# Hybrid attention layer: projections, biased softmax, gating, output projection, residual layer norm

A Trainium2 kernel in Tile, and a series of changes to it. Each change is traced through the code, then its result is given.

The fp32 operands of the projections, gates and output projection are split into an F32R high half (ScalarE copy) and a low half (VectorE subtraction), and each product there is three TensorE matmuls accumulated in PSUM. The q, k, v and some gate columns come from Strassen blocks whose results go to DRAM; a loop of 136 steps then runs scores, softmax, transposes and values for 32 heads of four query blocks. Each step also draws matmuls from the generator `fillers()`, which computes the remaining gate columns and half of the output projection. `later` queues work for the `close` of a step, and `held` keeps VectorE work that `behind_min` releases at the third and fourth of every four steps from step 3 on. The loop stands inside `tc.manual_schedule`, so TensorE, VectorE, ScalarE and the sync queue follow the traced order, while Tile supplies semaphores and slots.

## The inputs

The reference program's inputs, by name, type and shape:

~~~text
x: float32 [1, 512, 2048]
w_in: float32 [1, 2048, 8192]
w_out: float32 [1, 2048, 2048]
t5_bias: float32 [32, 16]
na_rpb: float32 [1, 16, 15, 31]
ln_gain: float32 [1, 2048]
ln_bias: float32 [1, 2048]
~~~

## The kernel

This version passes the check below. Parts that the changes do not touch are left out, as marked.

~~~python
import numpy as np
import concourse.bass as bass
import concourse.tile as tile
from concourse import mybir
F32 = mybir.dt.float32
F32R = mybir.dt.float32r
BF16 = mybir.dt.bfloat16
AF = mybir.ActivationFunctionType
ALU = mybir.AluOpType
D = 2048
S = 512
H = 16
KT = D // 128
PAIRS = 8
RPB = 15 * 31
PADB = 16
RPBW = 16 * RPB + 2 * PADB
ALPHA = 2.0 ** 0.25
EPS = 1e-5
BIG = 1e30
ROW = 1024
WARM = 6
HALF = 256
PROLOGUE = 10
def _buckets(rel):
    half, exact = 16, 8
    n = np.abs(rel)
    large = exact + (np.log(np.maximum(n, 1) / exact) / np.log(1024 / exact) * (half - exact)).astype(np.int64)
    large = np.minimum(large, half - 1)
    return (rel > 0).astype(np.int64) * half + np.where(n < exact, n, large)
def _bucket_rows():
    delta = np.arange(-511, 512)
    n = np.abs(delta)
    mult = (n <= 64) * 1.0 + (n <= 256) * (n % 4 == 0) + (n % 16 == 0)
    rows = np.zeros((33, ROW), np.float32)
    rows[_buckets(delta), np.arange(1023)] = -1.0
    with np.errstate(divide="ignore"):
        rows[32, :1023] = np.where(mult > 0, -np.log(mult), BIG)
    return rows
def _col_masks():
    m = np.full((3, 16, 48), BIG, np.float32)
    for cq in range(16):
        for v, (q0, k0, w) in enumerate(((0, 0, 24), (16, 8, 32), (48, 40, 24))):
            lo = min(max(q0 + cq - 8, 0), 48)
            for j in range(w):
                if lo <= k0 + j < lo + 16:
                    m[v, cq, j] = 0.0
    return np.ascontiguousarray(np.repeat(m.transpose(1, 0, 2), 8, axis=0))
def _view(t, offset, dims):
    return bass.AP(tensor=t.tensor, offset=t.offset + offset, ap=dims)
BLOCKS = (("k", 0), ("q", 0), ("v", 0), ("k", 1), ("q", 1), ("v", 1))
ORDER = [(m % 2, m // 2) for m in range(2 * PAIRS)]
EARLY, MID = 4, 4
AWAKE = 9
BIAS = ((0, 24), (192, 32), (448, 24))
BW = 640
def hybrid_layer(tc, xT, xn, w_in, w_early, w_mid, w_gate, w_out, t5x, brow, rpb, cmask, eye, gain, lbias, out):
    nc = tc.nc
    from contextlib import ExitStack
    with ExitStack() as ctx:
        const = ctx.enter_context(tc.tile_pool(name="const", bufs=1))
        arena = ctx.enter_context(tc.tile_pool(name="arena", bufs=1))
        small = ctx.enter_context(tc.tile_pool(name="small", bufs=4))
        dram = ctx.enter_context(tc.tile_pool(name="dram", bufs=1, space=bass.MemoryType.DRAM))
        pacc = ctx.enter_context(tc.tile_pool(name="pacc", bufs=4, space=bass.MemoryType.PSUM))
        pss = ctx.enter_context(tc.tile_pool(name="pss", bufs=2, space=bass.MemoryType.PSUM))
        pst = ctx.enter_context(tc.tile_pool(name="pst", bufs=2, space=bass.MemoryType.PSUM))
        def f(ap):
            return ap.bitcast(F32)
        def split(raw, hi, lo):
            nc.scalar.activation(hi, raw, AF.Copy)
            nc.vector.tensor_tensor(lo, raw, f(hi), ALU.subtract)
        sizes = {"x": 1024, "s": 2048, "c": 1024, "n": 512, "r": 1024, "h": 1024, "t": 1024, "b": 1152, "u": 1024}
        def slot(tag, dtype=F32, name=None):
            return arena.tile([128, sizes[tag[0]]], dtype, name=name or tag, tag=tag)
        class Ring:
            def __init__(self, *tags):
                self.tags, self.n = tags, 0
            def next(self, name, dtype=F32):
                tag = self.tags[self.n % len(self.tags)]
                self.n += 1
                return slot(tag, dtype, name)
        def bank(pool, name):
            tag = {id(pacc): "acc", id(pss): "sc", id(pst): "pt"}[id(pool)]
            return pool.tile([128, 512], F32, name=name, tag=tag)
        halves = Ring(*(f"h{i}" for i in range(6)))
        ring_b = Ring("b0", "b1")
        def load_split(ring, src, width=1024):
            raw = ring.next("wraw")[:, :width]
            nc.sync.dma_start(raw, src)
            h, l = halves.next("wh", F32R)[:, :width], halves.next("wl", F32R)[:, :width]
            split(raw, h, l)
            return h, l
        calm = arena.tile([128, 512], BF16, name="calm", tag="n0")
# ... lines 95 to 98 left out
        ident = const.tile([128, 128], F32, name="ident")
        eps = small.tile([128, 1], F32, name="eps", bufs=1)
        nc.vector.memset(eps, EPS)
        rows_d = dram.tile([H, 16, ROW], F32, name="rows_d")
        bias_d = dram.tile([H, 128, 560], F32, name="biasa_d"), dram.tile([H, 128, BW], F32, name="biasb_d")
        k_d = [dram.tile([PAIRS, 64, 2, 2, S], F32, name=f"k{g}_d") for g in range(2)]
        q_d = [dram.tile([PAIRS, 2, 128, S], F32, name=f"q{g}_d") for g in range(2)]
        sg_d = dram.tile([2 * PAIRS, 128, S], F32, name="sg_d")
        rc_d = dram.tile([2 * PAIRS, 8, 128], F32, name="rc_d")
        v_d = [dram.tile([PAIRS, 128, 4, 256], F32, name=f"v{g}_d") for g in range(2)]
# ... lines 109 to 115 left out
            def rows():
                for i in range(2):
                    ps = bank(pst, "pt")
                    nc.tensor.matmul(ps[0:16], t5, bt[0:33, 512 * i:512 * i + 512], start=True, stop=True)
                    nc.scalar.activation(row[0:16, 512 * i:512 * i + 512], ps[0:16], AF.Copy)
                for c in range(16):
                    nc.gpsimd.dma_start(rows_d[:, c], row[0:16, :ROW])
            return rows
        def prep_heads(h0):
            for h in range(h0, h0 + 4):
                bt = ring_b.next("bias")[:, :560]
                for r in range(8):
                    nc.gpsimd.dma_start(bt[16 * r:16 * r + 16],
                                        _view(rows_d, h * 16 * ROW + 463 - 64 * r, [[ROW - 1, 16], [1, 560]]))
                nc.gpsimd.dma_start(bias_d[0][h], bt)
        def prep_b(g):
            held = []
            def rows():
                b0 = slot("b0", F32, "rpbs")
                r = b0[:, :720].rearrange("p (d j) -> p d j", d=15)
                masks = b0[:, 720:864].rearrange("p (v j) -> p v j", v=3)
                held.extend((r, masks))
                nc.gpsimd.dma_start(masks, cmask)
                for c in range(16):
                    nc.gpsimd.dma_start(r[8 * c:8 * c + 8],
                                      _view(rpb, PADB + 8 * g * RPB - 1 + c * (RPBW - 1), [[RPB, 8], [31, 15], [1, 48]]))
            def table(v):
                r, masks = held
                w, o = BIAS[v][1], 16 if v == 0 else 8
                gt = slot("b1", F32, "gt")[:, :15 * w].rearrange("p (d j) -> p d j", d=15)
                nc.gpsimd.tensor_tensor(gt, masks[:, v:v + 1, 0:w].to_broadcast([128, 15, w]), r[:, :, o:o + w],
                                        ALU.subtract)
                held.append(gt.rearrange("p d j -> p (d j)"))
            def write(v):
                at, w = BIAS[v]
                for k in range(8):
                    nc.gpsimd.dma_start(_view(bias_d[1], (1024 * g + 16 * k) * BW + at, [[BW, 16], [128 * BW, 8], [1, 8 * w]]),
                                      held[2][:, w * (7 - k):w * (7 - k) + 8 * w])
                held.pop()
            def both(v):
                write(v - 1)
                table(v)
            return [rows, lambda: None, lambda: table(0), lambda: both(1), lambda: both(2), lambda: write(2)]
        X = [slot(f"x{k}", F32R, f"xk{k}").rearrange("p (s q) -> p s q", s=2) for k in range(KT)]
# ... lines 160 to 164 left out
        def operand(i, k):
            src, off = {1: (X, 0), 7: (X, HALF), 2: (X, 0), 4: (X, HALF), 5: (A5, 0), 6: (A6, 0), 3: (A3, 0)}[i]
            a = src[k + 8] if i in (2, 4) else src[k]
            return a[:, 0, off:off + HALF], a[:, 1, off:off + HALF]
        temps = Ring("t0", "t1", "t2", "t3")
        vst = Ring("t4", "t5", "u0")
        def store_v(g, ch, half, t, src):
            o = vst.next("vst", F32R).rearrange("p (h e) -> p h e", h=8)
            s = src.rearrange("p (h e) -> p h e", h=8)
            nc.scalar.activation(o[:, :, 0:64], s, AF.Copy)
            nc.vector.tensor_tensor(o[:, :, 64:128], s, f(o[:, :, 0:64]), ALU.subtract)
            for b in range(2):
                at = 4 * ch * 128 * 1024 + 64 * half * 1024 + 256 * (2 * t + b)
                nc.sync.dma_start(_view(v_d[g], at, [[1024, 64], [128 * 1024, 4], [1, 256]]),
                                  f(o.rearrange("p h e -> p (h e)")[64 * b:64 * b + 64]))
        def store_kq(kind, g, ch, half, b, src):
            o = vst.next("kst", F32R)
            hi, lo = o[:, 0:512], o[:, 512:1024]
# ... lines 183 to 188 left out
            for n in range(2):
                for i in range(2):
# ... lines 191 to 193 left out
                    else:
                        to = q_d[g][4 * ch + 2 * b + n][i].rearrange("c (b h q) -> c h b q", b=4, h=2)[:, half]
                        nc.sync.dma_start(to, f(o[:, i, n].rearrange("p (b q) -> p b q", b=4)))
        def turned_out(kind, two, b):
            pt = bank(pst, "pt")
            for n in range(2):
                o = pt[:, HALF * n:HALF * n + HALF]
                c = slice(256 * b + 128 * n, 256 * b + 128 * n + 128)
                for t in range(2):
                    if kind == "k":
                        to = o.rearrange("p (r b c) -> p b r c", r=4, b=4)[:, 2 * t:2 * t + 2]
                    else:
                        to = o[:, 128 * t:128 * t + 128]
                    nc.tensor.transpose(to, two[t][:, c], ident)
            return pt
        def silu(o, acc):
            nc.scalar.activation(o, acc, AF.Tanh, scale=0.5)
            nc.vector.scalar_tensor_tensor(o, o, 1.0, acc, op0=ALU.add, op1=ALU.mult)
        def plain_block(src):
# ... lines 213 to 215 left out
            width = 128 * EARLY
            def mms(n, k, w, j, c=slice(0, S)):
                h, l = X[k][:, 0, c], X[k][:, 1, c]
                m = slice(128 * j, 128 * j + 128)
                acc = accs[j][:, c]
                nc.tensor.matmul(acc, w[0][:, m], h, start=n == 0 and c.start == 0, stop=False)
                nc.tensor.matmul(acc, w[0][:, m], l, start=False, stop=False)
                nc.tensor.matmul(acc, w[1][:, m], h, start=False, stop=n == 15)
            raws, last = [], []
            for i in range(8):
                xr = slot(f"r{i}", F32, "xraw")[:, :1024].rearrange("p (s q) -> p s q", s=2)
                raws.append(xr)
                for s in range(2):
                    k, n = i + 8 * s, 2 * i + s
                    if n == 0:
# ... lines 231 to 233 left out
                        warm = small.tile([128, 1], F32, name="warm", bufs=1)
# ... lines 235 to 269 left out
        def combine(k, xr, sums):
            a11, a12 = (xr[:, s, :HALF] for s in range(2))
            c = sums.next("sums")[:, :768].rearrange("p (n q) -> p n q", n=3)
            c2 = late[k // 4][:, k % 4]
            nc.vector.tensor_tensor(c[:, 0:2], xr[:, 0].rearrange("p (n q) -> p n q", n=2), xr[:, :, HALF:], ALU.subtract)
            nc.vector.tensor_tensor(c[:, 2], a11, c[:, 1], ALU.subtract)
            nc.vector.tensor_tensor(c2, a12, c[:, 2], ALU.subtract)
            split(c[:, 1], A5[k][:, 0], A5[k][:, 1])
            split(c[:, 2], A6[k][:, 0], A6[k][:, 1])
            split(c[:, 0], X[k][:, 0, HALF:], X[k][:, 1, HALF:])
        late = [slot(f"t{2 + i}", F32, "late").rearrange("p (n q) -> p n q", n=4) for i in range(2)]
        sets = [("r0", "r1", "r2", "r3"), ("r4", "r5", "r6", "r7"), ("r8", "r9", "t6", "t7")]
        jobs, behind = [], {}
        def strassen_block(src, kind, g, hooks):
            base = len(jobs)
            units, tiles = (2, 1) if kind == "s" else (4, 2)
            def load(q, tags):
                def run():
                    for u in range(units):
                        raw = slot(tags[u], F32, "braw")
                        nc.sync.dma_start(raw, src[units * q + u])
                        raws[q].append(raw)
                return run
            raws = {q: [] for q in range(4)}
            def product(i, pool, q, other=None, onto=None):
                accs = [] if onto is None else onto
                first, skip = onto is None, onto is not None
                def add(u):
                    if other is not None:
                        nc.vector.tensor_tensor(raws[q][u], raws[q][u], raws[other][u], ALU.add)
                def high(u):
                    h = halves.next("wh", F32R)
                    nc.scalar.activation(h, raws[q][u], AF.Copy)
                    return h
                def low(u, h):
                    l = halves.next("wl", F32R)
                    nc.vector.tensor_tensor(l, raws[q][u], f(h), ALU.subtract)
                    return h, l
                def run(u, h, l):
                    if u == 0 and first:
                        accs.extend(bank(pool, "acc") for _ in range(tiles))
                    if kind == "s":
                        for kk in range(4):
                            k = 4 * u + kk
                            ah, al = operand(i, k)
                            for n in range(2):
                                c = slice(256 * kk + 128 * n, 256 * kk + 128 * n + 128)
                                o = accs[0][:, HALF * n:HALF * n + HALF]
                                nc.tensor.matmul(o, h[:, c], ah, start=first and k == 0 and n == 0, stop=False, skip_group_check=skip)
                                nc.tensor.matmul(o, h[:, c], al, start=False, stop=False, skip_group_check=skip)
                                nc.tensor.matmul(o, l[:, c], ah, start=False, stop=k == 7 and n == 1, skip_group_check=skip)
                    for t in range(2 if kind != "s" else 0):
                        for kk in range(2):
                            k = 2 * u + kk
                            ah, al = operand(i, k)
                            c = slice(512 * kk, 512 * kk + 512)
                            q = slice(128 * t, 128 * t + 128)
                            nc.tensor.matmul(accs[t], ah[:, q], h[:, c], start=first and k == 0, stop=False, skip_group_check=skip)
                            nc.tensor.matmul(accs[t], al[:, q], h[:, c], start=False, stop=False, skip_group_check=skip)
                            nc.tensor.matmul(accs[t], ah[:, q], l[:, c], start=False, stop=k == 7, skip_group_check=skip)
                    if u == units - 1:
                        next(hooks, lambda: None)()
                jobs.extend((lambda u=u: add(u), lambda u=u: high(u), lambda h, u=u: low(u, h),
                             lambda h, l, u=u: run(u, h, l)) for u in range(units))
                return accs
            def at(product_, u, fn):
                behind.setdefault(base + units * product_ + u, []).append(fn)
            def sub(o, x, y):
                nc.vector.tensor_tensor(o, x, y, ALU.subtract)
            made = {}
            def pair(name):
                if name not in made:
                    t = temps.next(name)
                    made[name] = [t[:, :512], t[:, 512:]]
                return made[name]
            p1 = product(1, pss, 0)
            p5 = product(5, pacc, 0, 1)
            p7 = product(7, pacc, 1, 3)
            p6 = product(6, pst, 0, 3)
            product(2, None, 2, onto=p1)
            product(3, None, 3, onto=p5)
            product(4, None, 0, 2, onto=p7)
            tags = list(sets)
            if kind == "s":
                for q, ahead, i, m in ((0, 6, 0, 0), (1, 5, 0, 2), (3, 3, 1, 0), (2, 0, 1, 2)):
                    behind.setdefault(base - ahead, []).append(load(q, tags[i][m:m + 2]))
            else:
                for q, ahead, i in ((0, 6, 0), (1, 4, 1), (3, 2, 2)):
                    behind.setdefault(base - ahead if base else -4, []).append(load(q, tags[i]))
                at(2, 2, load(2, tags[1]))
            def keep(t):
                nc.scalar.activation(pair("r1")[t], p1[t], AF.Copy)
            def combine_(t):
                r1, u3, w, c22 = (pair(n)[t] for n in ("r1", "u3", "w", "c22"))
                sub(w, r1, p6[t])
                nc.vector.tensor_tensor(u3, p7[t], w, ALU.add)
                sub(c22, p5[t], u3)
            def last(name, t):
                r1, w = pair("r1")[t], pair("w")[t]
                if name == "c11":
                    if kind in "kq":
                        nc.scalar.activation(pair("u3")[t], p1[t], AF.Copy)
                elif name == "c12":
                    sub(r1, p5[t], w)
                elif name == "c21":
                    nc.vector.tensor_tensor(w, p7[t], w, ALU.add)
            home = {"c22": "c22", "c11": "u3", "c12": "r1", "c21": "w"}
            for t in range(tiles):
                at(1, t, lambda t=t: keep(t))
                at(4, t, lambda t=t: combine_(t))
            outs = {}
            def turn_out(name, b):
                outs[name, b] = turned_out(kind, pair(home[name]), b)
            def put(name, ch, half, t):
                o = p1[t] if name == "c11" else pair(home[name])[t]
                if kind == "v":
                    store_v(g, ch, half, t, o)
                    return
                sg = vst.next("sg")[:, :512]
                silu(sg, o)
                for n in range(2):
                    nc.sync.dma_start(sg_d[EARLY + 2 * ch + n][:, HALF * half:HALF * half + HALF], sg[:, HALF * n:HALF * n + HALF])
            for t in range(tiles):
                for n, name, ch, half in ((4, "c22", 1, 1), (5, "c11", 0, 0), (6, "c12", 1, 0), (7, "c21", 0, 1)):
                    at(n, t, lambda t=t, name=name: last(name, t))
                    if kind not in "kq":
                        at(n, t + 1, lambda t=t, name=name, ch=ch, half=half: put(name, ch, half, t))
                        continue
                    at(n, t + 3, lambda t=t, name=name: turn_out(name, t))
                    at(n, t + 4, lambda t=t, name=name, ch=ch, half=half: store_kq(kind, g, ch, half, t, outs.pop((name, t))))
            sets[0], sets[2] = sets[2], sets[0]
        def run_blocks():
            ready = []
            for n in range(-4, len(jobs) + 8):
                if 0 <= n + 3 < len(jobs):
                    jobs[n + 3][0]()
                split_ = 0 <= n + 2 < len(jobs)
                if split_:
                    h = jobs[n + 2][1]()
# ... lines 409 to 423 left out
        with tc.manual_schedule(engines={mybir.EngineType.PE, mybir.EngineType.DVE, mybir.EngineType.Activation}):
            run_blocks()
        back = slot("s0", F32, "xback").rearrange("p (k q) -> p k q", k=8)
        for k in range(8):
            nc.sync.dma_start(back[:, k], xT[2 * k][:, HALF:])
            split(back[:, k], X[k][:, 0, HALF:], X[k][:, 1, HALF:])
        sg_out, sg_ring, rc_ring, y_ring = Ring("n6"), Ring("n8", "n9"), Ring("n10", "n11"), Ring("n5", "n7")
        stream = [w_gate[i] for i in range(2 * (2 * PAIRS - EARLY - MID))] + [w_out[8 * dc + u] for dc in range(4) for u in range(4)]
        raw_ring, raws, ready, lows_due = Ring("r8", "r9", "c0", "c1"), [], [], []
        step, tasks = [-PROLOGUE], {}
        held = []
        def later(k, fn, dve=False):
            tasks.setdefault(step[0] + k, []).append((fn, dve))
        def prepare():
            while lows_due:
                low = lows_due.pop(0)
                low()
                held[:] = [h for h in held if h[1] is not low]
            while stream and len(raws) < 4:
                raws.append(raw_ring.next("wraw"))
                nc.sync.dma_start(raws[-1], stream.pop(0))
            if not raws:
                return
            raw = raws.pop(0)
            h, l = halves.next("wh", F32R), halves.next("wl", F32R)
            ready.append((h, l))
            later(1, lambda: nc.scalar.activation(h, raw, AF.Copy))
            def low():
                if not done:
                    nc.vector.tensor_tensor(l, raw, f(h), ALU.subtract)
                    done.append(True)
            done = []
            lows_due.append(low)
            later(1 if step[0] % 4 else 2, low, 1)
        def next_weight():
            prepare()
            return ready.pop(0)
        s_ring, p_ring = Ring("n0", "n1"), Ring("n2", "n3", "n4")
        orders = "p (h b q) -> p b h q", "p (b h q) -> p b h q"
        def gate_unit(j):
            acc = bank(pacc, "acc")
            for u in range(2):
                wh, wl = next_weight()
                for n, (w, s) in enumerate(((wh, 0), (wh, 1), (wl, 0))):
                    for k in range(8):
                        nc.tensor.matmul(acc, w[:, k * 128:k * 128 + 128], X[8 * u + k][:, s],
                                         start=u == 0 and n == 0 and k == 0, stop=u == 1 and n == 2 and k == 7)
                        yield
            sg = sg_out.next("sgo")
            def second():
                nc.vector.scalar_tensor_tensor(sg, sg, 1.0, acc, op0=ALU.add, op1=ALU.mult)
                nc.gpsimd.dma_start(sg_d[j], sg)
            later(0, lambda: nc.scalar.activation(sg, acc, AF.Tanh, scale=0.5))
            later(1, second, 1)
        lows = []
        for i in range(2):
            ql = slot(f"t{4 * i + 3}", F32R, "ql").rearrange("p (a n) -> p a n", a=2)
            nc.gpsimd.memset(f(ql), 0.0)
            lows.append(ql)
        def load_kq(i):
            g, j = ORDER[i]
            t0 = 4 * (i % 2)
            kt = slot(f"t{t0}", F32R, "k").rearrange("p (a n) -> p a n", a=2)
            qt = slot(f"t{t0 + 1}", F32R, "q").rearrange("p (a n) -> p a n", a=2)
            ql = lows[i % 2]
            nc.sync.dma_start(f(kt.rearrange("p a n -> p (a n)")), k_d[g][j].rearrange("c s a q -> (c s) (a q)"))
            for a in range(2):
                nc.sync.dma_start(f(qt[:, a]), _view(q_d[g], (256 * j + 64 * a) * S, [[S, 64], [0, 2], [1, S]]))
            nc.sync.dma_start(f(ql[0:128:2]), q_d[g][j][1].rearrange("(a c) q -> c a q", a=2))
            loaded[i] = qt, ql, kt
        def load_v(i):
            g, j = ORDER[i]
            vv = slot(f"t{4 * (i % 2) + 2}", F32R, "vv").rearrange("p (b e) -> p b e", b=4)
            if g == 0:
                nc.sync.dma_start(f(vv.rearrange("p b e -> p (b e)")), v_d[g][j].rearrange("p b e -> p (b e)"))
            else:
                at = j * 128 * 1024
                for p0, c0, n, col, blk in ((0, 0, 4, 8, 0), (64, 0, 3, 0, 1), (64, 3, 1, 0, 0)):
                    nc.sync.dma_start(f(vv[p0:p0 + 64, c0:c0 + n].rearrange("p b e -> p (b e)")),
                                      _view(v_d[g], at + 1024 * col + 256 * blk,
                                            [[16 * 1024, 8], [1024, 8], [1, 256 * n]]))
            vs[i] = vv.rearrange("p b (h e) -> p b h e", h=2)
        def load_sg(i):
            sgs[i] = sg_ring.next("sg")
            nc.sync.dma_start(sgs[i], sg_d[i])
        def softmax(sc, bias, n, grp, i, col, to=0, p=None):
            s = s_ring.next("s")
            p = p_ring.next("p") if p is None else p
            mn = small.tile([128, 1], F32, name="mn", tag="mn")
            if col == 0:
                dens[i] = small.tile([128, 8], F32, name="den", tag="den")
# ... lines 515 to 520 left out
            def exponent():
                nc.scalar.activation(p[:, to:to + n].rearrange("p (b r c) -> p b r c", r=8, c=c),
                                     s[:, :n].rearrange(order, r=8, c=c), AF.Exp, bias=mn, scale=-1.0, accum_out=den)
            return p, exponent
        COLS = ((0, 24), (8, 32), (24, 32), (40, 24))
        loaded, vs, biases, probs, turned, dens, sgs, yt, rcs = {}, {}, {}, {}, {}, {}, {}, {}, {}
        def head(h):
            g, j = ORDER[h // 2]
            return g, h // 2, h % 2, 2 * j + h % 2
# ... lines 530 to 534 left out
        def load_bias(h):
            g, _, _, hg = head(h)
            bias = two[h % 2]
            n = BW if g else 560
            nc.sync.dma_start(bias[:, :n], bias_d[g][hg])
            biases[h] = bias
# ... lines 541 to 564 left out
        def turn(n):
            h, b = divmod(n, 4)
            p, nch = probs.pop(n)
            if b == 0:
                turned[h] = slot("s0", F32R, "th"), slot("s1", F32R, "tl")
            pt = bank(pst, "pt").rearrange("p (k q) -> p k q", k=4)
            for k in range(nch):
                nc.tensor.transpose(pt[:, k], p[:, k * 128:k * 128 + 128], ident)
            if head(h)[0] == 0:
                th, tl = (t.rearrange("p (k q) -> p k q", k=4)[:, :, 128 * b:128 * b + 128] for t in turned[h])
            else:
                th, tl = (t[:, 256 * b:256 * b + 256].rearrange("p (k q) -> p k q", k=2) for t in turned[h])
            nc.scalar.activation(th, pt[:, :nch], AF.Copy)
            nc.vector.tensor_tensor(tl, pt[:, :nch], f(th), ALU.subtract)
# ... lines 579 to 596 left out
        def share(i):
            turn8 = bank(pst, "pt")[0:8, 0:128]
            nc.tensor.transpose(turn8, dens[i], ident)
            rc = rc_ring.next("rc")
            def send():
                nc.scalar.activation(row, turn8, AF.Copy)
                nc.gpsimd.dma_start(rc_d[i], row)
                for a in range(2):
                    nc.gpsimd.dma_start(rc[64 * a:64 * a + 64], _view(rc_d, 1024 * i + 512 * a, [[0, 64], [1, 512]]))
                rcs[i] = rc
            later(0, send)
        def gate(i):
            yp = yt[i].rearrange(orders[1], b=4, h=2)
            nc.vector.tensor_tensor(yp, yp, sgs[i].rearrange(orders[0], b=4, h=2), ALU.mult)
        def gated(i):
            y = yt[i]
            t = slot(y_tags[i], F32R, "yk").rearrange("p (s q) -> p s q", s=2)
            yk.append(t)
            def divide():
                nc.vector.tensor_tensor(y, y, rcs[i], ALU.mult)
                later(0, high)
            def high():
                nc.scalar.activation(t[:, 0], y, AF.Copy, scale=0.5)
                hold(2, low)
            def low():
                nc.vector.scalar_tensor_tensor(t[:, 1], y, 0.5, f(t[:, 0]), op0=ALU.mult, op1=ALU.subtract)
                split_y.add(i)
            hold(2, divide)
        y_tags = [f"r{i}" for i in range(8)] + [f"x{i}" for i in range(6)] + ["x14", "x15"]
        yk, z, split_y = [], [], set()
        st = [small.tile([128, 4 + i // 3, 6], F32, name=f"st{i}", tag=f"st{i}", bufs=1) for i in range(4)]
        def out_load(ring, dc, u):
            return load_split(ring, w_out[dc * 8 + u])
        def out_mms(acc, t, u, wh, wl, first, last, part=slice(0, 512)):
            c = slice(t * 128, t * 128 + 128)
            for kk in range(2):
                k = 2 * u + kk
                assert k in split_y
                wk = slice(kk * 512 + part.start, kk * 512 + part.stop)
                for n, (s, w) in enumerate(((0, wh), (1, wh), (0, wl))):
                    nc.tensor.matmul(acc[:, part], yk[k][:, s, c], w[:, wk], start=first and kk == 0 and n == 0,
                                     stop=last and kk == 1 and n == 2)
                    yield
        def keep(t, to, acc):
            if t % 2:
                nc.vector.tensor_copy(to, acc)
            else:
                nc.scalar.activation(to, acc, AF.Copy)
        def out_first(dc):
            if dc % 2 == 0:
                for t in range(4):
                    z[t].append(slot(f"x{6 + 2 * t + dc // 2}", F32, f"z{t}").rearrange("p (s q) -> p s q", s=2))
            accs = []
            for u in range(4):
                wh, wl = next_weight()
                for t in range(4):
                    if u == 0:
                        accs.append(bank(pacc, "acc"))
                    yield from out_mms(accs[t], t, u, wh, wl, u == 0, u == 3)
                    if u == 3:
                        later(0, lambda t=t: keep(t, z[t][dc // 2][:, dc % 2], accs[t]))
        def fillers():
            for j in range(EARLY + MID, 2 * PAIRS):
                yield from gate_unit(j)
            z.extend([] for _ in range(4))
            for dc in range(4):
                yield from out_first(dc)
        tmp, row = (lambda t: (t[:, :512], t[0:8, 512:640]))(slot("u0", F32, "tmp"))
        filler = fillers()
        def fill(n):
            for _ in range(n):
                next(filler, None)
        def hold(rank, fn):
            held.insert(sum(r <= rank for r, _ in held), (rank, fn))
        def behind_min(n):
            for _ in range(min(n, len(held))):
                held.pop(0)[1]()
        def close():
            for fn, dve in tasks.pop(step[0], ()):
                if dve and 0 <= step[0] < 134:
                    hold(dve, fn)
                else:
                    fn()
            step[0] += 1
        load_kq(0)
        load_bias(0)
        load_v(0)
        engines = {mybir.EngineType.PE, mybir.EngineType.SP, mybir.EngineType.DVE, mybir.EngineType.Activation}
        with tc.manual_schedule(engines=engines):
            prepare()
            for _ in range(3):
                close()
            while step[0] < 0:
                fill(7)
                close()
            for n in range(136):
                b, i = n % 4, n // 8
                mixing = n % 4 == 2 and 6 <= n <= 130
                amount = ((5, 6, 4, 6) if n < 64 else (6, 7, 4, 6))[b]
                if b == 0 and n < 124:
                    load_bias(n // 4 + 1)
                if n % 8 == 0 and n < 120:
                    load_kq(i + 1)
                if n % 8 == 4 and n < 128:
                    if n < 120:
                        load_v(i + 1)
                    load_sg(i)
                exponent = scores(n) if n < 128 else None
                if mixing:
                    if exponent:
                        exponent()
                    behind_min(2)
                    fill(2)
                    mine, theirs, y, t = values(n // 4 - 1)
                    nc.scalar.activation(t, theirs, AF.Copy)
                    nc.vector.tensor_tensor(y, mine, t, ALU.add)
                    fill(amount - 2)
                else:
                    fill(2)
                if 2 <= n < 130:
                    turn(n - 2)
                if b == 3 or n >= 134:
                    behind_min(99 if n >= 134 else 2 if len(held) > 3 or held and held[0][0] == 1 else 1)
                if not mixing:
                    if exponent:
                        exponent()
                    fill(amount - 2)
                if n >= 8 and n % 8 == 0:
                    later(0, lambda i=i: nc.vector.reciprocal(dens[i - 1], dens[i - 1]))
                if n >= 8 and n % 8 == 1:
                    share(i - 1)
                if n >= 8 and n % 8 == 4:
                    later(0, lambda i=i: gate(i - 1), 4)
                if n % 8 == 1 and 2 <= i < 2 * PAIRS:
                    gated(i - 2)
                if n % 8 == 7 and i >= 2 * PAIRS - 1:
                    gated(i - 1)
                close()
            for n in (0, 400):
                fill(n)
                while tasks or held:
                    behind_min(99)
                    close()
        z = [[zt[i // 2][:, i % 2] for i in range(4)] for zt in z]
        gb, bb = [], []
        for tiles, src, first in ((gb, gain, 0), (bb, lbias, 6)):
            for i in range(4):
                t = slot(f"n{first + i}", F32, "gain")
                nc.sync.dma_start(t, _view(src, 512 * i, [[0, 128], [1, 512]]))
                tiles.append(t)
        xl = {}
        def load_x(i):
            for t in range(4):
                if t % 2 == 0:
                    two = slot(f"s{t // 2}", F32, "xl").rearrange("p (t q) -> p t q", t=2)
                xl[t, i] = two[:, t % 2]
                nc.sync.dma_start(xl[t, i], xn[128 * t:128 * t + 128, 1024 * i:1024 * i + 1024])
        def residual(dc, t):
            xs = xl[t, dc // 2][:, 512 * (dc % 2):512 * (dc % 2) + 512]
            nc.vector.scalar_tensor_tensor(z[t][dc], xs, ALPHA, z[t][dc], op0=ALU.mult, op1=ALU.add)
        def finish(dc, t, acc, part=slice(0, 512), n=None):
            nc.vector.tensor_tensor(z[t][dc][:, part], acc[:, part], z[t][dc][:, part], ALU.add)
            nc.vector.bn_stats(st[t][:, dc if n is None else n], z[t][dc][:, part])
        def norm(t):
            mv = small.tile([128, 2], F32, name="mv", tag="mv")
            rs = small.tile([128, 1], F32, name="rs", tag="rs")
            nm = small.tile([128, 1], F32, name="nm", tag="nm")
            def centre(i):
                zt = z[t][i]
                nc.vector.scalar_tensor_tensor(zt, zt, mv[:, 0:1], gb[i], op0=ALU.subtract, op1=ALU.mult)
            def rescale(i):
                zt = z[t][i]
                nc.vector.scalar_tensor_tensor(zt, zt, rs, bb[i], op0=ALU.mult, op1=ALU.add)
                nc.sync.dma_start(out[t * 128:t * 128 + 128, 512 * i:512 * i + 512], zt)
# ... lines 771 to 790 left out
        def shift_rows():
            raw, parts = slot("u0", F32, "lnraw"), slot("h0", F32R, "lnparts")
            for i, src in enumerate((gain, lbias)):
                nc.sync.dma_start(raw[:, 12 * i:12 * i + 12].rearrange("p (c j) -> p c j", c=3),
                                  _view(src, 0, [[4, 128], [512, 3], [1, 4]]))
            split(raw[:, :24], parts[:, :24], parts[:, 24:48])
            groups = slot("h1", F32R, "lnrows"), slot("h2", F32R, "lnrows")
            groups = groups[0][:, :512], groups[0][:, 512:], groups[1][:, :512]
            for r, at in enumerate((0, 24, 0, 12, 36)):
                for c in range(3):
                    nc.sync.dma_start(f(groups[c][r:r + 1]), f(parts[:, at + 4 * c:at + 4 * c + 4]))
            return groups
        def last_norm(rows):
            t = 3
            mv = small.tile([128, 2], F32, name="mv", tag="mv")
            rs = small.tile([128, 1], F32, name="rs", tag="rs")
            nm = small.tile([128, 1], F32, name="nm", tag="nm")
            nc.vector.bn_aggr(mv, st[t])
            nc.scalar.activation(rs, mv[:, 1:2], AF.Sqrt, bias=eps)
            def centre(i):
                zt = z[t][i]
                nc.vector.scalar_tensor_tensor(zt, zt, mv[:, 0:1], gb[i], op0=ALU.subtract, op1=ALU.mult)
            queues = [nc.sync, nc.scalar]
            def rescale(i, part, by):
                zt = z[t][i][:, part]
                nc.vector.scalar_tensor_tensor(zt, zt, rs, by, op0=ALU.mult, op1=ALU.add)
                queue = queues.pop(0)
                queues.append(queue)
                queue.dma_start(out[384:512, 512 * i + part.start:512 * i + part.stop], zt)
# ... lines 820 to 857 left out
        nms = small.tile([128, 8], F32R, name="nms", bufs=1)
# ... lines 859 to 892 left out
def _weights(w_in, w_out):
    w = w_in.reshape(KT, 128, 8192)
    def wide(m, c):
        a = m[:, :, c:c + 512].reshape(8, 2, 128, 512)
        return a.transpose(0, 2, 1, 3).reshape(8, 128, 1024)
    def narrow(c):
        a = w[:, :, c:c + 128].reshape(2, 8, 128, 128)
        return a.transpose(0, 2, 1, 3).reshape(2, 128, 1024)
    order = [i + 8 * s for i in range(8) for s in range(2)]
    gate = [4096 * g + 3072 + 128 * j for g, j in ORDER]
    early = np.concatenate([w[order][:, :, c:c + 128] for c in gate[:EARLY]], axis=2)
    blocks = []
    for kind, g in BLOCKS:
        c = 4096 * g + 1024 * "qkv".index(kind)
        half = [w[8 * i:8 * i + 8, :, c + 512 * j:c + 512 * j + 512].reshape(4, 2, 128, 512) for i in range(2) for j in range(2)]
        blocks.append(np.concatenate(half).transpose(0, 2, 1, 3).reshape(16, 128, 1024))
    wo = w_out.reshape(KT, 128, D)[[8 * g + j for g, j in ORDER]]
    mid = []
    for i in range(2):
        for j in range(2):
            a = np.concatenate([w[8 * i:8 * i + 8, :, c:c + 128] for c in gate[EARLY + 2 * j:EARLY + 2 * j + 2]], axis=2)
            mid.append(a.reshape(2, 4, 128, 256).transpose(0, 2, 1, 3).reshape(2, 128, 1024))
    return (np.concatenate(blocks), early, np.concatenate(mid), np.concatenate([narrow(c) for c in gate[EARLY + MID:]]),
            np.concatenate([wide(wo, 512 * i) for i in range(4)]))
def kernel(x, w_in, w_out, t5_bias, na_rpb, ln_gain, ln_bias):
    import concourse.bacc as _bacc
    from concourse.bass_utils import run_bass_kernel_spmd as _run
    x, w_in, w_out, t5_bias, na_rpb, ln_gain, ln_bias = (
        np.asarray(a) for a in (x, w_in, w_out, t5_bias, na_rpb, ln_gain, ln_bias))
    xs = x.reshape(8, 4, 16, D).transpose(1, 0, 2, 3).reshape(S, D)
    wi, we, wm, wg, wo = _weights(w_in[0], w_out[0])
    arrays = {
        "xT": np.ascontiguousarray(x.reshape(2, 4, 4, 16, D).transpose(0, 2, 1, 3, 4).reshape(S, D).T.reshape(2, 8, 128, S).transpose(1, 0, 2, 3)).reshape(KT, 128, S),
        "xn": np.ascontiguousarray(xs),
        "w_in": wi,
        "w_early": we,
        "w_mid": wm,
        "w_gate": wg,
        "w_out": wo,
        "t5x": np.concatenate([t5_bias, np.ones((1, H), np.float32)]),
        "brow": _bucket_rows(),
        "rpb": np.tile(np.pad(na_rpb.reshape(-1), PADB), (16, 1)),
        "cmask": _col_masks(),
        "eye": np.eye(128, dtype=np.float32),
        "gain": np.ascontiguousarray(ln_gain.reshape(1, D)),
        "lbias": np.ascontiguousarray(ln_bias.reshape(1, D)),
    }
    nc = _bacc.Bacc("TRN2", target_bir_lowering=False, num_devices=1, dynamic_dma_scratch_size=1024)
    arrays = {f"in_{n}": a for n, a in arrays.items()}
    aps = {n[3:]: nc.dram_tensor(n, a.shape, mybir.dt.from_np(a.dtype), kind="ExternalInput").ap()
           for n, a in arrays.items()}
    out = nc.dram_tensor("out_0", (S, D), F32, kind="ExternalOutput").ap()
    with tile.TileContext(nc, schedule_with_timeline_sim=True) as tc:
        hybrid_layer(tc, out=out, **aps)
    r = _run(nc, [arrays], core_ids=[0])
    got = r.results[0]["out_0"].reshape(4, 8, 16, D).transpose(1, 0, 2, 3)
    return np.ascontiguousarray(got).reshape(1, S, D)
~~~

## The check

Each version is built for the chip and then run in the instruction-level simulator with its race detector on. The run must end, and the outputs must be finite and agree with the reference within bounds. A version can fail by a data race (a PSUM bank conflict among them), a semaphore race, a deadlock, NaN or inf, wrong values, a read of memory that it has not written, or a refusal by the build. The simulator fills memory that was never written with NaN and refuses most reads of bytes that still belong to an earlier tile. Tile gives a tile its slot at its first write; tiles of one tag take their slots in the order in which the code first writes them, while other ready work may be reordered; a deadlock over slots is found when the kernel is built.

## Change 1, to the kernel above

~~~diff
--- before.py
+++ after.py
@@ -435,10 +435,6 @@
         def later(k, fn, dve=False):
             tasks.setdefault(step[0] + k, []).append((fn, dve))
         def prepare():
-            while lows_due:
-                low = lows_due.pop(0)
-                low()
-                held[:] = [h for h in held if h[1] is not low]
             while stream and len(raws) < 4:
                 raws.append(raw_ring.next("wraw"))
                 nc.sync.dma_start(raws[-1], stream.pop(0))
@@ -449,12 +445,14 @@
             ready.append((h, l))
             later(1, lambda: nc.scalar.activation(h, raw, AF.Copy))
             def low():
+                if low in held:
+                    held.remove(low)
                 if not done:
                     nc.vector.tensor_tensor(l, raw, f(h), ALU.subtract)
                     done.append(True)
             done = []
             lows_due.append(low)
-            later(1 if step[0] % 4 else 2, low, 1)
+            later(2, low, True)
         def next_weight():
             prepare()
             return ready.pop(0)
@@ -465,6 +463,8 @@
             for u in range(2):
                 wh, wl = next_weight()
                 for n, (w, s) in enumerate(((wh, 0), (wh, 1), (wl, 0))):
+                    if n == 2:
+                        lows_due.pop(0)()
                     for k in range(8):
                         nc.tensor.matmul(acc, w[:, k * 128:k * 128 + 128], X[8 * u + k][:, s],
                                          start=u == 0 and n == 0 and k == 0, stop=u == 1 and n == 2 and k == 7)
@@ -474,7 +474,7 @@
                 nc.vector.scalar_tensor_tensor(sg, sg, 1.0, acc, op0=ALU.add, op1=ALU.mult)
                 nc.gpsimd.dma_start(sg_d[j], sg)
             later(0, lambda: nc.scalar.activation(sg, acc, AF.Tanh, scale=0.5))
-            later(1, second, 1)
+            later(1, second, True)
         lows = []
         for i in range(2):
             ql = slot(f"t{4 * i + 3}", F32R, "ql").rearrange("p (a n) -> p a n", a=2)
@@ -487,8 +487,7 @@
             qt = slot(f"t{t0 + 1}", F32R, "q").rearrange("p (a n) -> p a n", a=2)
             ql = lows[i % 2]
             nc.sync.dma_start(f(kt.rearrange("p a n -> p (a n)")), k_d[g][j].rearrange("c s a q -> (c s) (a q)"))
-            for a in range(2):
-                nc.sync.dma_start(f(qt[:, a]), _view(q_d[g], (256 * j + 64 * a) * S, [[S, 64], [0, 2], [1, S]]))
+            nc.sync.dma_start(f(qt), _view(q_d[g], j * 256 * S, [[S, 64], [0, 2], [64 * S, 2], [1, S]]))
             nc.sync.dma_start(f(ql[0:128:2]), q_d[g][j][1].rearrange("(a c) q -> c a q", a=2))
             loaded[i] = qt, ql, kt
         def load_v(i):
@@ -617,11 +616,11 @@
                 later(0, high)
             def high():
                 nc.scalar.activation(t[:, 0], y, AF.Copy, scale=0.5)
-                hold(2, low)
+                held.insert(0, low)
             def low():
                 nc.vector.scalar_tensor_tensor(t[:, 1], y, 0.5, f(t[:, 0]), op0=ALU.mult, op1=ALU.subtract)
                 split_y.add(i)
-            hold(2, divide)
+            held.insert(0, divide)
         y_tags = [f"r{i}" for i in range(8)] + [f"x{i}" for i in range(6)] + ["x14", "x15"]
         yk, z, split_y = [], [], set()
         st = [small.tile([128, 4 + i // 3, 6], F32, name=f"st{i}", tag=f"st{i}", bufs=1) for i in range(4)]
@@ -646,15 +645,14 @@
             if dc % 2 == 0:
                 for t in range(4):
                     z[t].append(slot(f"x{6 + 2 * t + dc // 2}", F32, f"z{t}").rearrange("p (s q) -> p s q", s=2))
-            accs = []
+            accs = [bank(pacc, "acc") for _ in range(4)]
             for u in range(4):
                 wh, wl = next_weight()
+                lows_due.pop(0)()
                 for t in range(4):
-                    if u == 0:
-                        accs.append(bank(pacc, "acc"))
                     yield from out_mms(accs[t], t, u, wh, wl, u == 0, u == 3)
                     if u == 3:
-                        later(0, lambda t=t: keep(t, z[t][dc // 2][:, dc % 2], accs[t]))
+                        later(0, lambda t=t: keep(t, z[t][dc // 2][:, dc % 2], accs[t]), t % 2 == 1)
         def fillers():
             for j in range(EARLY + MID, 2 * PAIRS):
                 yield from gate_unit(j)
@@ -666,15 +664,13 @@
         def fill(n):
             for _ in range(n):
                 next(filler, None)
-        def hold(rank, fn):
-            held.insert(sum(r <= rank for r, _ in held), (rank, fn))
         def behind_min(n):
             for _ in range(min(n, len(held))):
-                held.pop(0)[1]()
+                held.pop(0)()
         def close():
             for fn, dve in tasks.pop(step[0], ()):
                 if dve and 0 <= step[0] < 134:
-                    hold(dve, fn)
+                    held.append(fn)
                 else:
                     fn()
             step[0] += 1
@@ -716,7 +712,7 @@
                 if 2 <= n < 130:
                     turn(n - 2)
                 if b == 3 or n >= 134:
-                    behind_min(99 if n >= 134 else 2 if len(held) > 3 or held and held[0][0] == 1 else 1)
+                    behind_min(99 if n >= 134 else 1 if len(held) < 4 else 2)
                 if not mixing:
                     if exponent:
                         exponent()
@@ -726,7 +722,7 @@
                 if n >= 8 and n % 8 == 1:
                     share(i - 1)
                 if n >= 8 and n % 8 == 4:
-                    later(0, lambda i=i: gate(i - 1), 4)
+                    later(0, lambda i=i: gate(i - 1), True)
                 if n % 8 == 1 and 2 <= i < 2 * PAIRS:
                     gated(i - 2)
                 if n % 8 == 7 and i >= 2 * PAIRS - 1:
~~~

The change holds the low-half splits, `second`, `gate` and odd-`t` `keep` calls in one unranked list, takes lows from `lows_due` at the point of use, allocates the four `acc` banks up front, and loads `qt` with one DMA. Two things are to be checked: whether every held `keep` and `second` is traced before the matmul that reuses its `acc` bank, and whether the single DMA fills `qt` as the pair did.

Each `next(filler, None)` traces one matmul: 49 before step 0, 21 per four steps, 23 from `n` = 64. Gate units take 384, each `out_first` 96. The last `second` runs at `n` = 66; its bank is wanted at 67. Matmul 481, in `n` = 80, queues the `keep` of `t` = 3, and `held` becomes the `keep`s of `t` = 1 and 3. At 81 `gated(8)` inserts `divide` in front. At 82 `divide` and the first `keep` run, then `high` inserts its `low`. At 83 three entries are held, so only that `low` runs.

Matmul 499, later in 83, first writes the new `accs[3]`. Three new banks and the old `accs[3]` fill the four slots. The remaining `keep` is traced at 86, behind the VectorE subtraction of `turn(82)` at 84, which needs transposes queued on TensorE behind matmul 499. The circle is closed.

Both forms of the `qt` load name row `256 * j + 64 * a` + c for partitions 2c and 2c + 1 of `qt[:, a]`.

Verdict: it deadlocks.

Result: the version deadlocked.

~~~text
DeadlockException: Deadlock detected!
Tile wraw_8790 (needed by I-8791, InstDMACopy from kernel.py::90) is waiting for a slot of tag 'b0' of pool 'arena' (bufs=1); all of that tag's slots are held by biases_4966.
Tile wraw_8820 (needed by I-8821, InstDMACopy from kernel.py::90) is waiting for a slot of tag 'b1' of pool 'arena' (bufs=1); all of that tag's slots are held by biases_4967.
Tile lnraw_8928 (needed by I-8930, InstDMACopy from kernel.py::790) is waiting for a slot of tag 'u0' of pool 'arena' (bufs=1); all of that tag's slots are held by tmp_4976.
Tile acc_7264 (needed by I-7357, InstMatmult from kernel.py::636) is waiting for a slot of tag 'acc' (without tag= or offset=, a tile's tag is its name) of pool 'pacc' (bufs=4); all of that tag's slots are held by acc_6789, acc_7261, acc_7262, acc_7263.
[cut]
~~~

## Change 2, to the kernel above

~~~diff
--- before.py
+++ after.py
@@ -436,9 +436,7 @@
             tasks.setdefault(step[0] + k, []).append((fn, dve))
         def prepare():
             while lows_due:
-                low = lows_due.pop(0)
-                low()
-                held[:] = [h for h in held if h[1] is not low]
+                lows_due.pop(0)()
             while stream and len(raws) < 4:
                 raws.append(raw_ring.next("wraw"))
                 nc.sync.dma_start(raws[-1], stream.pop(0))
@@ -449,12 +447,14 @@
             ready.append((h, l))
             later(1, lambda: nc.scalar.activation(h, raw, AF.Copy))
             def low():
+                if low in held:
+                    held.remove(low)
                 if not done:
                     nc.vector.tensor_tensor(l, raw, f(h), ALU.subtract)
                     done.append(True)
             done = []
             lows_due.append(low)
-            later(1 if step[0] % 4 else 2, low, 1)
+            later(2, low, True)
         def next_weight():
             prepare()
             return ready.pop(0)
@@ -465,6 +465,8 @@
             for u in range(2):
                 wh, wl = next_weight()
                 for n, (w, s) in enumerate(((wh, 0), (wh, 1), (wl, 0))):
+                    if n == 2:
+                        lows_due.pop(0)()
                     for k in range(8):
                         nc.tensor.matmul(acc, w[:, k * 128:k * 128 + 128], X[8 * u + k][:, s],
                                          start=u == 0 and n == 0 and k == 0, stop=u == 1 and n == 2 and k == 7)
@@ -474,7 +476,7 @@
                 nc.vector.scalar_tensor_tensor(sg, sg, 1.0, acc, op0=ALU.add, op1=ALU.mult)
                 nc.gpsimd.dma_start(sg_d[j], sg)
             later(0, lambda: nc.scalar.activation(sg, acc, AF.Tanh, scale=0.5))
-            later(1, second, 1)
+            later(1, second, True)
         lows = []
         for i in range(2):
             ql = slot(f"t{4 * i + 3}", F32R, "ql").rearrange("p (a n) -> p a n", a=2)
@@ -617,11 +619,11 @@
                 later(0, high)
             def high():
                 nc.scalar.activation(t[:, 0], y, AF.Copy, scale=0.5)
-                hold(2, low)
+                held.insert(0, low)
             def low():
                 nc.vector.scalar_tensor_tensor(t[:, 1], y, 0.5, f(t[:, 0]), op0=ALU.mult, op1=ALU.subtract)
                 split_y.add(i)
-            hold(2, divide)
+            held.insert(0, divide)
         y_tags = [f"r{i}" for i in range(8)] + [f"x{i}" for i in range(6)] + ["x14", "x15"]
         yk, z, split_y = [], [], set()
         st = [small.tile([128, 4 + i // 3, 6], F32, name=f"st{i}", tag=f"st{i}", bufs=1) for i in range(4)]
@@ -646,12 +648,10 @@
             if dc % 2 == 0:
                 for t in range(4):
                     z[t].append(slot(f"x{6 + 2 * t + dc // 2}", F32, f"z{t}").rearrange("p (s q) -> p s q", s=2))
-            accs = []
+            accs = [bank(pacc, "acc") for _ in range(4)]
             for u in range(4):
                 wh, wl = next_weight()
                 for t in range(4):
-                    if u == 0:
-                        accs.append(bank(pacc, "acc"))
                     yield from out_mms(accs[t], t, u, wh, wl, u == 0, u == 3)
                     if u == 3:
                         later(0, lambda t=t: keep(t, z[t][dc // 2][:, dc % 2], accs[t]))
@@ -666,15 +666,13 @@
         def fill(n):
             for _ in range(n):
                 next(filler, None)
-        def hold(rank, fn):
-            held.insert(sum(r <= rank for r, _ in held), (rank, fn))
         def behind_min(n):
             for _ in range(min(n, len(held))):
-                held.pop(0)[1]()
+                held.pop(0)()
         def close():
             for fn, dve in tasks.pop(step[0], ()):
                 if dve and 0 <= step[0] < 134:
-                    hold(dve, fn)
+                    held.append(fn)
                 else:
                     fn()
             step[0] += 1
@@ -716,7 +714,7 @@
                 if 2 <= n < 130:
                     turn(n - 2)
                 if b == 3 or n >= 134:
-                    behind_min(99 if n >= 134 else 2 if len(held) > 3 or held and held[0][0] == 1 else 1)
+                    behind_min(99 if n >= 134 else 1 if len(held) < 4 else 2)
                 if not mixing:
                     if exponent:
                         exponent()
@@ -726,7 +724,7 @@
                 if n >= 8 and n % 8 == 1:
                     share(i - 1)
                 if n >= 8 and n % 8 == 4:
-                    later(0, lambda i=i: gate(i - 1), 4)
+                    later(0, lambda i=i: gate(i - 1), True)
                 if n % 8 == 1 and 2 <= i < 2 * PAIRS:
                     gated(i - 2)
                 if n % 8 == 7 and i >= 2 * PAIRS - 1:
~~~

The change replaces the ranked `held` list with a plain one, makes `low` remove itself from it, pops `lows_due` in `gate_unit` at `n == 2` as well as in `prepare`, and allocates the four `accs` up front. Two things are to be checked: whether the `low` popped in `gate_unit` follows the activation that writes its `h`, and whether `gate` and `divide` update `y` before `high` reads it.

`next_weight` calls `prepare`, whose loop empties `lows_due`, so the `low` of the weight about to be returned has run by then; then one `low`, for the following weight, is appended. The pop at `n == 2` takes that newer entry, 16 matmuls after its `prepare`. The activation writing its `h` is due through `later(1, ...)` in the next step's `close`. No step in the gate phase fills more than 7 matmuls, so two steps cover at most 14, and the weight's 17th matmul lies after that `close`. `held.remove(low)` and `done` limit the split to one execution.

`gate(i)` enters `held` at the `close` of step 8i + 12; `gated(i)`, for i up to 13, inserts `divide` at 8i + 17. Step 8i + 14 runs two entries. The list with most ahead of its gate, at 20, is `second`, `low`, `gate`; matmul 161 removes the `low` at 21, and the other two run at 22. Elsewhere at most one entry precedes the gate. `gate(14)` runs at 126, before `gated(14)` at 127; `gate(15)` runs at 134, before `gated(15)` at 135. Since `divide` itself queues `high`, both updates precede the read.

Verdict: it passes the check.

Result: the version passed the check.

## Change 3, to the kernel above

~~~diff
--- before.py
+++ after.py
@@ -50,7 +50,7 @@
     return bass.AP(tensor=t.tensor, offset=t.offset + offset, ap=dims)
 BLOCKS = (("k", 0), ("q", 0), ("v", 0), ("k", 1), ("q", 1), ("v", 1))
 ORDER = [(m % 2, m // 2) for m in range(2 * PAIRS)]
-EARLY, MID = 4, 4
+EARLY, MID = 4, 6
 AWAKE = 9
 BIAS = ((0, 24), (192, 32), (448, 24))
 BW = 640
@@ -282,11 +282,12 @@
         jobs, behind = [], {}
         def strassen_block(src, kind, g, hooks):
             base = len(jobs)
-            units, tiles = (2, 1) if kind == "s" else (4, 2)
+            units, tiles = 4, 2
+            cols, wide = (128 * MID // 2, (512, HALF * (MID // 2 - 2))) if kind == "s" else (512, (512, 512))
             def load(q, tags):
                 def run():
                     for u in range(units):
-                        raw = slot(tags[u], F32, "braw")
+                        raw = slot(tags[u], F32, "braw")[:, :2 * cols]
                         nc.sync.dma_start(raw, src[units * q + u])
                         raws[q].append(raw)
                 return run
@@ -298,26 +299,27 @@
                     if other is not None:
                         nc.vector.tensor_tensor(raws[q][u], raws[q][u], raws[other][u], ALU.add)
                 def high(u):
-                    h = halves.next("wh", F32R)
+                    h = halves.next("wh", F32R)[:, :2 * cols]
                     nc.scalar.activation(h, raws[q][u], AF.Copy)
                     return h
                 def low(u, h):
-                    l = halves.next("wl", F32R)
+                    l = halves.next("wl", F32R)[:, :2 * cols]
                     nc.vector.tensor_tensor(l, raws[q][u], f(h), ALU.subtract)
                     return h, l
                 def run(u, h, l):
                     if u == 0 and first:
-                        accs.extend(bank(pool, "acc") for _ in range(tiles))
+                        accs.extend(bank(pool, "acc")[:, :n] for n in wide)
                     if kind == "s":
-                        for kk in range(4):
-                            k = 4 * u + kk
+                        for kk in range(2):
+                            k = 2 * u + kk
                             ah, al = operand(i, k)
-                            for n in range(2):
-                                c = slice(256 * kk + 128 * n, 256 * kk + 128 * n + 128)
-                                o = accs[0][:, HALF * n:HALF * n + HALF]
-                                nc.tensor.matmul(o, h[:, c], ah, start=first and k == 0 and n == 0, stop=False, skip_group_check=skip)
+                            for n in range(MID // 2):
+                                c = slice(cols * kk + 128 * n, cols * kk + 128 * n + 128)
+                                o = accs[n // 2][:, HALF * (n % 2):HALF * (n % 2) + HALF]
+                                nc.tensor.matmul(o, h[:, c], ah, start=first and k == 0 and n % 2 == 0, stop=False, skip_group_check=skip)
                                 nc.tensor.matmul(o, h[:, c], al, start=False, stop=False, skip_group_check=skip)
-                                nc.tensor.matmul(o, l[:, c], ah, start=False, stop=k == 7 and n == 1, skip_group_check=skip)
+                                nc.tensor.matmul(o, l[:, c], ah, start=False, stop=k == 7 and (n % 2 == 1 or n == MID // 2 - 1),
+                                                 skip_group_check=skip)
                     for t in range(2 if kind != "s" else 0):
                         for kk in range(2):
                             k = 2 * u + kk
@@ -340,7 +342,7 @@
             def pair(name):
                 if name not in made:
                     t = temps.next(name)
-                    made[name] = [t[:, :512], t[:, 512:]]
+                    made[name] = [t[:, :512], t[:, 512:512 + wide[1]]]
                 return made[name]
             p1 = product(1, pss, 0)
             p5 = product(5, pacc, 0, 1)
@@ -350,13 +352,9 @@
             product(3, None, 3, onto=p5)
             product(4, None, 0, 2, onto=p7)
             tags = list(sets)
-            if kind == "s":
-                for q, ahead, i, m in ((0, 6, 0, 0), (1, 5, 0, 2), (3, 3, 1, 0), (2, 0, 1, 2)):
-                    behind.setdefault(base - ahead, []).append(load(q, tags[i][m:m + 2]))
-            else:
-                for q, ahead, i in ((0, 6, 0), (1, 4, 1), (3, 2, 2)):
-                    behind.setdefault(base - ahead if base else -4, []).append(load(q, tags[i]))
-                at(2, 2, load(2, tags[1]))
+            for q, ahead, i in ((0, 6, 0), (1, 4, 1), (3, 2, 2)):
+                behind.setdefault(base - ahead if base else -4, []).append(load(q, tags[i]))
+            at(2, 2, load(2, tags[1]))
             def keep(t):
                 nc.scalar.activation(pair("r1")[t], p1[t], AF.Copy)
             def combine_(t):
@@ -385,10 +383,10 @@
                 if kind == "v":
                     store_v(g, ch, half, t, o)
                     return
-                sg = vst.next("sg")[:, :512]
+                sg = vst.next("sg")[:, :wide[t]]
                 silu(sg, o)
-                for n in range(2):
-                    nc.sync.dma_start(sg_d[EARLY + 2 * ch + n][:, HALF * half:HALF * half + HALF], sg[:, HALF * n:HALF * n + HALF])
+                for n in range(wide[t] // HALF):
+                    nc.sync.dma_start(sg_d[EARLY + MID // 2 * ch + 2 * t + n][:, HALF * half:HALF * half + HALF], sg[:, HALF * n:HALF * n + HALF])
             for t in range(tiles):
                 for n, name, ch, half in ((4, "c22", 1, 1), (5, "c11", 0, 0), (6, "c12", 1, 0), (7, "c21", 0, 1)):
                     at(n, t, lambda t=t, name=name: last(name, t))
@@ -692,7 +690,7 @@
             for n in range(136):
                 b, i = n % 4, n // 8
                 mixing = n % 4 == 2 and 6 <= n <= 130
-                amount = ((5, 6, 4, 6) if n < 64 else (6, 7, 4, 6))[b]
+                amount = ((3, 5, 3, 5) if n < 76 else (5, 6, 4, 6))[b]
                 if b == 0 and n < 124:
                     load_bias(n // 4 + 1)
                 if n % 8 == 0 and n < 120:
@@ -910,8 +908,9 @@
     mid = []
     for i in range(2):
         for j in range(2):
-            a = np.concatenate([w[8 * i:8 * i + 8, :, c:c + 128] for c in gate[EARLY + 2 * j:EARLY + 2 * j + 2]], axis=2)
-            mid.append(a.reshape(2, 4, 128, 256).transpose(0, 2, 1, 3).reshape(2, 128, 1024))
+            n = MID // 2
+            a = np.concatenate([w[8 * i:8 * i + 8, :, c:c + 128] for c in gate[EARLY + n * j:EARLY + n * j + n]], axis=2)
+            mid.append(a.reshape(4, 2, 128, 128 * n).transpose(0, 2, 1, 3).reshape(4, 128, 256 * n))
     return (np.concatenate(blocks), early, np.concatenate(mid), np.concatenate([narrow(c) for c in gate[EARLY + MID:]]),
             np.concatenate([wide(wo, 512 * i) for i in range(4)]))
 def kernel(x, w_in, w_out, t5_bias, na_rpb, ln_gain, ln_bias):
~~~

The change raises `MID` to 6, so the Strassen gate block uses four units and two accumulators, the second half as wide, repacks `w_mid` to match, and lowers the per-step fill amounts. Two things are to be checked: whether the `start` flags over three column groups clear each bank of `accs` only before its first product, and whether `split_y` holds each `k` before `out_mms` reaches it.

With `MID // 2` = 3, groups `n` = 0 and 1 fill the two halves of `accs[0]`, and `n` = 2 fills 256 columns of `accs[1]`. The flag `start=first and k == 0 and n % 2 == 0` is set once per bank, on the first matmul issued there. The Trainium skill's PSUM page says that such a matmul clears the written bits of the whole 2 KiB bank on the quadrants it writes, here all four. Group 1 comes after group 0, finds its bits clear and overwrites; every later matmul adds. Products 2, 3 and 4 pass `onto`, so `first` is false and they only add.

Six gate units take 288 matmuls: 49 before step 0, 16 per four steps up to `n` = 76, then 21. `out_first(0)` begins with matmul 289 in `n` = 59 and reaches `k` = 7 at matmul 364, in 77. `gated(7)` holds `divide` at 73 behind one weight `low`; `behind_min(2)` runs both at 74, `high` follows in that `close`, and the `low` adding 7 runs at 75. Smaller `k` were queued at least eight steps earlier, so the assertion holds.

Verdict: it passes the check.

Result: the version passed the check.

## Change 4, on top of change 3

~~~diff
--- before.py
+++ after.py
@@ -472,7 +472,7 @@
                 nc.vector.scalar_tensor_tensor(sg, sg, 1.0, acc, op0=ALU.add, op1=ALU.mult)
                 nc.gpsimd.dma_start(sg_d[j], sg)
             later(0, lambda: nc.scalar.activation(sg, acc, AF.Tanh, scale=0.5))
-            later(1, second, 1)
+            later(1, second, 3)
         lows = []
         for i in range(2):
             ql = slot(f"t{4 * i + 3}", F32R, "ql").rearrange("p (a n) -> p a n", a=2)
@@ -644,12 +644,12 @@
             if dc % 2 == 0:
                 for t in range(4):
                     z[t].append(slot(f"x{6 + 2 * t + dc // 2}", F32, f"z{t}").rearrange("p (s q) -> p s q", s=2))
-            accs = []
+            while any(r == 3 for r, _ in held):
+                held.pop([r for r, _ in held].index(3))[1]()
+            accs = [bank(pacc, "acc") for _ in range(4)]
             for u in range(4):
                 wh, wl = next_weight()
                 for t in range(4):
-                    if u == 0:
-                        accs.append(bank(pacc, "acc"))
                     yield from out_mms(accs[t], t, u, wh, wl, u == 0, u == 3)
                     if u == 3:
                         later(0, lambda t=t: keep(t, z[t][dc // 2][:, dc % 2], accs[t]))
@@ -714,7 +714,7 @@
                 if 2 <= n < 130:
                     turn(n - 2)
                 if b == 3 or n >= 134:
-                    behind_min(99 if n >= 134 else 2 if len(held) > 3 or held and held[0][0] == 1 else 1)
+                    behind_min(99 if n >= 134 else 1 if len(held) < 4 else 2)
                 if not mixing:
                     if exponent:
                         exponent()
~~~

The change gives `second` rank 3, runs all held rank-3 entries at the start of `out_first`, allocates the four `accs` there together, and bases the `behind_min` count on the length of `held` alone. Two things are to be checked: whether the last gate unit's `second` is traced before `out_first` writes the bank it reads, and whether `split_y` holds each `k` before `out_mms` uses `yk[k]`.

Matmul 289, last of `n` = 59, resumes the last gate unit, queues its `second` by `later(1, second, 3)` for the `close` of 60, and enters `out_first(0)` at once. The new `while` loop finds no rank 3 in `held`, because that `second` is still in `tasks`. The banks are first written at matmuls 289, 295, 301 and 307, in steps 59, 61, 63 and 64. Three slots are already free: the `second` calls of units 12, 13 and 14 ran at 30, 38 and 54. At the `close` of 60 `held` is a weight `low` (rank 1), `second` (3) and `gate` (4); `behind_min(2)` at 62 runs the first two. The fourth slot is therefore released ahead of matmul 307.

`out_mms` reaches `k` = 6 at matmul 361 and 7 at 364, both in 77. The `low` for 6 waits behind a weight split at 67 and runs at 70. `gated(7)` queues `divide` at 73 behind one weight `low`; both run at 74, `high` follows in `close`, and one entry runs at 75, which adds 7. Entries 0 to 5 are in `split_y` by 59, when the phase begins.

Verdict: it passes the check.

Result: the version passed the check.

## Change 5, on top of change 2

~~~diff
--- before.py
+++ after.py
@@ -435,8 +435,6 @@
         def later(k, fn, dve=False):
             tasks.setdefault(step[0] + k, []).append((fn, dve))
         def prepare():
-            while lows_due:
-                lows_due.pop(0)()
             while stream and len(raws) < 4:
                 raws.append(raw_ring.next("wraw"))
                 nc.sync.dma_start(raws[-1], stream.pop(0))
@@ -465,8 +463,6 @@
             for u in range(2):
                 wh, wl = next_weight()
                 for n, (w, s) in enumerate(((wh, 0), (wh, 1), (wl, 0))):
-                    if n == 2:
-                        lows_due.pop(0)()
                     for k in range(8):
                         nc.tensor.matmul(acc, w[:, k * 128:k * 128 + 128], X[8 * u + k][:, s],
                                          start=u == 0 and n == 0 and k == 0, stop=u == 1 and n == 2 and k == 7)
~~~

The change removes both places that run entries of `lows_due`, the loop in `prepare` and the pop in `gate_unit`, so each `low` runs only through `later` and `held`. Two things are to be checked: whether every `low` is traced before the first matmul that reads its `wl`, and whether every `low` is traced before the `halves` and `raw_ring` slots it reads are written again.

Matmuls come 49 before step 0, 21 per four steps, and 23 from `n` = 64; weight m, counted from 0, starts at matmul 24m + 1. Weight 17 is prepared at matmul 385, in 63, so `later(2, low, True)` puts its `low` into `held` at the `close` of 65. Ahead of it stand `divide` from `gated(6)` and the last `second`. Step 66 runs those two, and `high` inserts its own `low` in front. At 67 two entries are held, so one runs: that inserted `low`.

Weight 17 starts at matmul 409, in 68, and matmul 411 takes `(0, wl)`. The split that writes this `wl` leaves `held` only at 70. The read has no earlier writer to wait for. `halves` has six tags and a weight takes two, so the bytes still belong to the `wl` of weight 14.

The reload of this weight's `raw` slot is traced at 68, ahead of the `low`, but a slot passes on only after its last reader, so the DMA waits. The `h` slot is wanted three weights later. That place holds; the first does not.

Verdict: it reads memory that it has not written, or goes out of bounds.

Result: the version read memory that it had not written, or went out of bounds.

~~~text
RuntimeError: Attempt to read data for sbuf tensor wl_6802 (id: 1036) accessed memory that's potentially conflicting with
  - wl_6422 (line 75, 
~~~
